# A change to a kernel

A Trainium2 kernel in raw Bass. Each change is traced through the code before it is run; then its result is given, and at the end why.

## The inputs

From the reference program:

~~~python
D_MODEL = 1024
BATCH = 1
SEQ = 256
DEPTH = 2
GRID_W = 64
CTX_LEN = 256
EPS = 1e-6
N_MOD = 6
HEAD_DIM = 64
N_Q_HEADS = 8
N_KV_HEADS = 2
Q_PER_KV = N_Q_HEADS // N_KV_HEADS
WINDOW = 128
ATTN_BLOCK = 128
BAND = 3 * ATTN_BLOCK
ROPE_BASE = 10000.0
FNET_GROUPS = 4
FNET_GROUP_DIM = 128
FNET_WIDTH = FNET_GROUPS * FNET_GROUP_DIM
HYENA_WIDTH = 512
HYENA_ORDER = 2
SHORT_CONV = 3
FILTER_EMB = 33
FILTER_BANDS = (FILTER_EMB - 1) // 2
FILTER_HIDDEN = 64
DECAY_TARGET = 1e-2
FAST_DECAY_PCT = 0.3
SLOW_DECAY_PCT = 1.5
ATTN_WIDTH = N_Q_HEADS * HEAD_DIM
KV_WIDTH = N_KV_HEADS * HEAD_DIM
N_BRANCHES = 3
Q_OFF = 0
K_OFF = Q_OFF + ATTN_WIDTH
V_OFF = K_OFF + KV_WIDTH
F_OFF = V_OFF + KV_WIDTH
H_OFF = F_OFF + FNET_WIDTH
G_OFF = H_OFF + (HYENA_ORDER + 1) * HYENA_WIDTH
IN_WIDTH = G_OFF + N_BRANCHES * D_MODEL
N_EXPERTS = 16
N_GROUPS = 4
EXPERTS_PER_GROUP = N_EXPERTS // N_GROUPS
TOP_K = 2
EXPERT_FF = 1024
EXPERT_BLOCK = 128
~~~

The reference program's inputs, by name, type and shape:

~~~text
x: float32 [1, 256, 1024]
c: float32 [1, 1024]
ctx: float32 [1, 256, 1024]
c_ctx: float32 [1024]
w_mod: float32 [2, 1024, 6144]
b_mod: float32 [2, 6144]
norm_mix: float32 [2, 1024]
norm_ffn: float32 [2, 1024]
w_in: float32 [2, 1024, 5888]
attn_sink: float32 [2, 8]
conv_w: float32 [2, 3, 1536]
conv_b: float32 [2, 1536]
filt_w1: float32 [2, 33, 64]
filt_b1: float32 [2, 64]
filt_freq: float32 [2, 64]
filt_w2: float32 [2, 64, 64]
filt_b2: float32 [2, 64]
filt_w3: float32 [2, 64, 2048]
hyena_bias: float32 [2, 2, 512]
w_branch_attn: float32 [2, 512, 1024]
w_branch_fnet: float32 [2, 512, 1024]
w_branch_hyena: float32 [2, 512, 1024]
w_out: float32 [2, 1024, 1024]
w_router: float32 [1024, 16]
b_router: float32 [16]
w_exp_gate: float32 [2, 16, 1024, 1024]
w_exp_up: float32 [2, 16, 1024, 1024]
w_exp_down: float32 [2, 16, 1024, 1024]
norm_final: float32 [1024]
~~~

## The kernel

This version passes the check below. Parts that the changes do not touch are left out, as marked.

~~~python
from contextlib import ExitStack
import numpy as np
import concourse.bass as bass
from concourse import mybir
F32 = mybir.dt.float32
F32R = mybir.dt.float32r
I32 = mybir.dt.int32
ALU = mybir.AluOpType
ACT = mybir.ActivationFunctionType
AX = mybir.AxisListType
P = 128
D = 1024
KB = D // P
SEQ = 256
DEPTH = 2
HD = 64
NH = 8
NKV = 2
NE = 16
EPS = 1e-6
HY = 512
CH = 512
SLOT = KB * CH
HALF = SLOT // 2
# ... lines 25 to 31 stand in the diff
W_OFF = {"q": 0, "kv": 512, "f": 768, "v": 1280, "x1": 1792, "x2": 2304, "ga": 2816, "gf": 3840, "gh": 4864}
ROWS_PER_PART = 64
# ... lines 34 to 36 left out
TWO_PI = (6.28125, 0.0019350051879882812, 3.019915981956753e-07)
# ... lines 38 to 64 left out
    T = tokens_of(l)
    out = [("row", 0), ("row", 1)] if l == 0 else [("row", 0)]
    for tb in T:
# ... lines 68 to 83 left out
    T = tokens_of(l)
# ... lines 85 to 95 left out
        for tb in T:
            job("act", "in", l, c, tb)
        for tb in late_rows(l) if c == "x2" else ():
            for half in range(2):
                job("dve", "hT", l, 0, tb, half)
    for tb in T:
        job("act", "in", l, "q", tb)
    for tb in range(4):
        job("act", "in", l, "kv", tb)
    for tb in T:
        job("act", "in", l, "f", tb)
    for tb in range(4):
        job("act", "kT", l, tb)
    for tb in T:
# ... lines 110 to 135 left out
    for tb in T:
# ... lines 137 to 144 left out
    for tb in T:
        for half in range(2):
# ... lines 147 to 171 left out
GROUPS = [(l, part) for l in range(DEPTH) for part in range(3)]
# ... lines 173 to 205 left out
    half = np.pi * (np.outer(255 - 2 * p, 2 * f + 1) % 2048) / 1024
# ... lines 207 to 213 left out
        cols = slice(32 * i, 32 * (i + 1))
# ... lines 215 to 225 left out
def hybrid_kernel(nc, A, out):
# ... lines 227 to 237 left out
    TAKEN, seen = {}, {"act": 0, "dve": 0}
    for n in order:
        seen[taker[n]] += 1
        TAKEN[n] = seen[taker[n]]
# ... lines 242 to 248 left out
        last = tokens_of(l)[-1]
# ... lines 250 to 262 left out
        for key, _, _ in mix[n_mix:until]:
# ... lines 264 to 273 left out
    with ctx:
        def sb(name, shape, dt=F32):
            return ctx.enter_context(nc.sbuf_tensor(name, shape, dt))
        def sem(name):
            return ctx.enter_context(nc.semaphore(name))
        bank = [ctx.enter_context(nc.psum_tensor(f"bank{i}", [P, 512], F32)) for i in range(8)]
# ... lines 280 to 288 left out
        mixed = sb("mixed", [P, 7168])
# ... lines 290 to 300 left out
        M = 3 * SLOT
        def lent(a, n):
            return ring[:, M + a:M + a + n]
# ... lines 304 to 311 left out
        merged = lent(0, 4096).rearrange("p (t n) -> p t n", t=4)
        spectra = lent(6144, 4096).rearrange("p (o b n) -> p o b n", o=2, b=4)
        made_spectra = [spectra, mixed[:, 0:4096].rearrange("p (o b n) -> p o b n", o=2, b=4)]
        hstages = [lent(at, 1024).rearrange("p (i n) -> p i n", i=2) for at in (6144, 4096)]
        gate_half = [lent(at, 2048).rearrange("p (t n) -> p t n", t=4) for at in (10240, 8192)]
        merge_tmp = lent(7168, 512)
        out_tmp = lent(7680, 512)
        hid = [a.rearrange("p (i n) -> p i n", i=4) for a in (lent(11264, 1024), mixed[:, 2560:3584])]
        pq = lent(11264, 1024).rearrange("p (i n) -> p i n", i=2)
        w3 = [mixed[:, at:at + 1024].rearrange("p (o n) -> p o n", o=2) for at in (0, 6144)]
        decay = [t.rearrange("p (i n) -> p i n", i=2) for t in (mixed[:, 1024:2048], work[:, 6144:7168])]
        feats = [mixed[0:33, 2304:2560], work[0:33, 7168:7424]]
        w1 = [mixed[0:33, 2048:2112], work[0:33, 7424:7488]]
        w2 = [mixed[0:64, 2112:2240], work[0:64, 7488:7616]]
# ... lines 326 to 350 left out
        end_a = ring[:, 0:HALF].rearrange("p (i n) -> p i n", i=2)
        end_b = ring[:, HALF:2 * HALF].rearrange("p (i n) -> p i n", i=2)
# ... lines 353 to 362 left out
        xs = mixed[:, 0:2048].rearrange("p (i n) -> p i n", i=2)
        place = [mixed[:, at:at + 512].rearrange("p (t n) -> p t n", t=4) for at in (0, 3072)]
        slot_no = mixed[:, 512:640]
        silu = mixed[:, 4096:5120].rearrange("p (i n) -> p i n", i=2)
        hexp = mixed[:, 5120:6144].rearrange("p (i n) -> p i n", i=2)
        ys = work[:, 2048:4096].rearrange("p (i n) -> p i n", i=2)
# ... lines 369 to 372 left out
        w_hi = parts("w_hi", [P, N_SPLIT, HALF], ring_at + 4 * M)
        w_lo = parts("w_lo", [P, N_SPLIT, HALF], ring_at + 4 * (M + N_SPLIT * HALF))
        hexpT_hi = parts("hexpT_hi", [P, 2, KB, P], hT_at)
        hexpT_lo = parts("hexpT_lo", [P, 2, KB, P], hT_at + 4 * 2048)
        xsT_hi = parts("xsT_hi", [P, 2, KB, P], mixed_at + 4 * 2048)
        xsT_lo = parts("xsT_lo", [P, 2, KB, P], work_at)
# ... lines 379 to 409 left out
        w_tok = sb("w_tok", [P, 2, 4])
# ... lines 411 to 416 left out
        pace = fcol[:, 0, 0:2]
# ... lines 418 to 429 left out
        slot_loaded = [sem(f"slot_loaded{i}") for i in range(6)]
# ... lines 431 to 442 left out
        mm_done = sem("mm_done")
# ... lines 444 to 450 stand in the diff
        ab_loaded = sem("ab_loaded")
# ... lines 452 to 456 left out
        rows_ready = sem("rows_ready")
# ... lines 458 to 504 left out
        xt_lo = sem("xt_lo")
        hi_done = sem("hi_done")
        lo_done = sem("lo_done")
        w_used = sem("w_used")
        silu_done = sem("silu_done")
        h_done = sem("h_done")
        ht_mm = sem("ht_mm")
        ht_hi = sem("ht_hi")
        ht_lo = sem("ht_lo")
        ys_took = sem("ys_took")
        ys_stored = [sem(f"ys_stored{i}") for i in range(2)]
        got_loaded = [sem(f"got_loaded{i}") for i in range(4)]
        got_ready = sem("got_ready")
        combined = sem("combined")
# ... lines 519 to 521 left out
        zero_rows_stored = sem("zero_rows_stored")
        last_shared = sem("last_shared")
# ... lines 524 to 533 stand in the diff
        SQUARES = [0, 4, 8, 12, 14]
        ROOTS = [0, 1, 5, 7, 9]
        ROWS_AT = {(0, 0): 0, (0, 1): 4, (1, 0): 8, (1, 1): 12}
# ... lines 537 to 547 left out
        def unit_src(u):
            l, part = GROUPS[u // KB]
# ... lines 550 to 555 left out
        def slot(s, cols=CH):
            return ring[:, s * SLOT:s * SLOT + KB * cols].rearrange("p (k n) -> p k n", k=KB)
        def quarter_w(l, name, e, q):
            rows = slice(2 * P * q, 2 * P * (q + 1))
            if isinstance(e, int):
                return A[name][l, e, rows, :].rearrange("(k p) n -> p k n", k=2)
            return A[name][l, bass.ds(e, 1), rows, :].rearrange("o (k p) n -> p (o k) n", k=2)
        def quarter(key, q):
            cols = 256 if key[0] == "in" and key[2] == "kv" else CH
# ... lines 565 to 569 left out
        def high_of(key, q):
            if key[0] == "o" and key[2] == 1:
                return o_hi[:, (q + 2) % 4, :]
# ... lines 573 to 578 stand in the diff
        def ready_at(e, p):
            if isinstance(e, int):
                p = p - 8 if e == NE else p
                return (PER_EXPERT * e - 4 if e else 0) + p + 1
            return e * PER_EXPERT + (p - 3)
        def position(e, p):
            if isinstance(e, int) and e == 0:
                return p
            return (p + 2 - (8 if isinstance(e, int) and e == NE else 0)) % N_RAW
# ... lines 588 to 601 left out
        def _(sp):
# ... lines 603 to 637 left out
            for l in range(DEPTH):
# ... lines 639 to 684 left out
                def load(e, p):
                    i = position(e, p) % N_RAW
                    if isinstance(e, int) and e == 0 and p < N_RAW:
                        wait_place(i)
                        if i // 2 == 2:
# ... lines 690 to 704 stand in the diff
                    owner[i] = (lo_done, (l + 1) * PER_LAYER - N_RAW + i + 1)
                o = over[l]
                sp.wait_ge(dve_took, TAKEN[("tot", l)])
                busiest = sp.value_load(most[0:1, 0:1], min_val=0, max_val=512)
                with sp.If(busiest > P):
                    sp.wait_ge(w_used, (l + 1) * PER_LAYER)
# ... lines 711 to 732 left out
        def _(pool):
# ... lines 734 to 800 left out
            for l in range(DEPTH):
# ... lines 802 to 884 left out
                for e in range(2, NE + 2 if l + 1 < DEPTH else NE + 1):
                    if e < NE:
                        pool.wait_ge(xt_mm, 2 * (Lb + e - 1))
# ... lines 888 to 890 left out
                    if e == 2 and l + 1 < DEPTH:
                        for dst, src in filter_weights(l + 1):
                            pool.dma_start(dst, src).then_inc(filt_loaded[l + 1], 16)
# ... lines 894 to 900 stand in the diff
                    pool.dma_start(ys_rows[:, e - 2, :], ys[:, e % 2, :]).then_inc(ys_stored[e % 2], 16)
                o = over[l]
                def gather_end(done):
                    for k, tb in enumerate(T):
# ... lines 905 to 909 left out
                    if done:
                        pool.wait_ge(o["got"], 32 * len(T))
                        for k, tb in enumerate(T):
                            for i2, got in ((0, end_a), (1, end_b)):
                                pool.indirect_dma_start(got[:, k, :], None, ys_over[l][:, :],
                                                        bass.IndirectOffsetOnAxis(ap=idx_beyond[:, i2, tb:tb + 1], axis=0),
                                                        bounds_check=P * m_over - 1, oob_is_err=False)\
                                    .then_inc(o["got"], 16)
                        pool.wait_ge(o["got"], 64 * len(T))
# ... lines 919 to 934 stand in the diff
                            k = pool.snap(b * NE + e)
                            pool.dma_start(idx_over[:, :], over_rows[:, bass.ds(k, 1)]).then_inc(o["idx"], 16)
                            pool.wait_ge(o["idx"], k * 16 + 16)
                            pool.wait_ge(o["pace"], k * 2 + 1)
                            nc.gpsimd.tensor_tensor(pace, pace, pace, ALU.subtract).then_inc(o["pace"], 1)
                            pool.indirect_dma_start(xs[:, 0, :], None, h2_of[l][:, :],
                                                    bass.IndirectOffsetOnAxis(ap=idx_over[:, 0:1], axis=0))\
                                .then_inc(o["xs"], 16)
                            pool.wait_ge(o["ys"], k + 1)
                            pool.wait_ge(o["pace"], k * 2 + 2)
                            nc.gpsimd.tensor_tensor(pace, pace, pace, ALU.subtract).then_inc(o["pace"], 1)
# ... lines 946 to 991 left out
        def _(act):
# ... lines 993 to 1060 left out
            def filter_step(l, g):
                if g < 2:
                    rows = slice(0, 64 if g == 0 else P)
                    act.wait_ge(sin_in, 2 * l + g + 1)
                    nc.scalar.activation(hid[l][rows, 2 + g, :], hid[l][rows, 0, :], ACT.Sin).then_inc(sin_out, 1)
                if g in (2, 3):
                    o = g - 2
                    for sign in (1, 0):
                        for tt in range(2):
                            act.wait_ge(dve_took, TAKEN[("f3", l, o, sign, tt)])
                            nc.scalar.activation(filt_abs[l][o][sign][:, tt, :], filt_pm[l][o][:, sign, tt, :], ACT.Abs)\
                                .then_inc(diff_abs, 1)
                if g in (5, 7):
                    o = g // 7
                    b = take(("fr", l, o))
                    nc.scalar.activation(rnorm[l][o], b[:, :], ACT.Copy).then_inc(act_took, 1)
# ... lines 1077 to 1085 left out
            for l in range(DEPTH):
# ... lines 1087 to 1262 left out
                Wb = l * PER_LAYER
                def high(e, p):
                    pos = position(e, p)
                    i = pos % N_RAW
                    if isinstance(e, int):
                        n = ready_at(e, p) - 1
                        act.wait_ge(slot_loaded[i], 16 * (loaded[i] + n // N_RAW + 1))
                    else:
                        act.wait_ge(slot_loaded[i], e * 32 + 16 * (loaded[i] + (p - 4 - i) // N_RAW + 1))
                    if isinstance(e, int) and ready_at(e, p) <= N_SPLIT:
                        act.wait_ge(dve_took, TAKEN[("o", l, 1, T[-1])])
                    else:
                        act.wait_ge(w_used, ready_at(e, p) + (Wb - N_SPLIT))
                    nc.scalar.activation(w_hi[:, pos % N_SPLIT, :], raw(i), ACT.Copy).then_inc(hi_done, 1)
# ... lines 1277 to 1284 left out
                def take_xs(e, par):
                    for half in range(2):
                        act.wait_ge(xt_mm, e * 2 + (2 * Lb + half + 1))
                        nc.scalar.activation(xsT_hi[:, par, 4 * half:4 * half + 4, :],
                                             bank[turned_at(e) + half][:, :].rearrange("p (k n) -> p k n", k=4), ACT.Copy)\
                            .then_inc(xt_hi, 1)
                def take_h(e, par):
                    for half in range(2):
                        act.wait_ge(ht_mm, e * 2 + (2 * Lb + half + 1))
# ... lines 1294 to 1299 stand in the diff
                        for b in range(2):
                            act.wait_ge(h2_stored[b], 16 * (T_BEFORE[l] + len(T)) // 2)
                    if not (isinstance(e, int) and e + Lb == 0):
                        act.wait_ge(h_done, e * 2 + 2 * Lb)
                    for n in range(2):
                        nc.scalar.activation(silu[:, n, :], bank[2 + 2 * n][:, :], ACT.Silu).then_inc(silu_done, 1)
                def expert(e, par):
                    for p in range(turns(e)):
# ... lines 1308 to 1311 left out
                        if isinstance(e, int) and e == 1 and p == 4:
                            take_h(0, 0)
                            if l + 1 == DEPTH:
                                act.wait_ge(last_mm, 1)
                                nc.scalar.activation(last_turned, bank[0][:, 0:2 * P].rearrange("p (t n) -> p t n", t=2),
                                                     ACT.Copy).then_inc(last_kept, 1)
                        if p == 4:
                            gate(e)
                        if isinstance(e, int) and e == 0:
                            if p == 5:
# ... lines 1322 to 1334 stand in the diff
                with act.Fori(1, NE // 2 - 1) as i:
# ... lines 1336 to 1366 stand in the diff
                    for _ in split_high(("in", l + 1, "v")):
                        pass
                    for g in (2, 3):
                        filter_step(l + 1, g)
                    weigh(l, early_blocks(l), GOT_EARLY[l])
                    filter_step(l + 1, 5)
                    squares(2 * (l + 1), range(2), lambda k: act.wait_ge(combined, T_BEFORE[l] + k + 1))
# ... lines 1374 to 1381 left out
        def _(dve):
            steps = [0]
            took = [0]
            def link(ins):
                steps[0] += 1
                ins.then_inc(dve_step, 1)
                dve.wait_ge(dve_step, steps[0])
# ... lines 1389 to 1393 left out
            def TT(o, a, b, op):
                return nc.vector.tensor_tensor(o, a, b, op)
            def modulation(g):
                part = GROUPS[g][1]
                rows, scale = group_stage(g)
# ... lines 1399 to 1410 left out
            def add_unit(l, br, kind, q):
# ... lines 1412 to 1415 left out
                src, loaded, v = unit_at(u)
# ... lines 1417 to 1421 left out
                for i, to in enumerate(unit_sums[g]):
                    by = c_act[:, k, i:i + 1]
                    if k == 0:
                        ins = nc.vector.tensor_scalar(to, src, by, None, ALU.mult)
                    else:
                        dve.wait_ge(unit_added, ADDED[u - 1] - len(unit_sums[g]) + i + 1)
# ... lines 1428 to 1433 stand in the diff
                    b = bank[EARLY_BANK - n]
                h0, h1 = hid[l][rows, 0, :], hid[l][rows, 1, :]
# ... lines 1436 to 1447 stand in the diff
                    nc.vector.tensor_scalar(hid[l][:, 2, :], hid[l][:, 3, :], side, None, ALU.mult).then_inc(hid_ready, 1)
# ... lines 1449 to 1478 left out
            def filter_step(l, g):
                if g < 2:
                    hidden_layer(l, g)
                elif g in (2, 3):
                    for _ in taps(l, g - 2):
                        pass
                elif g in (4, 6):
                    tap_norm(l, g // 6)
                else:
                    tap_spectra(l, g // 7)
# ... lines 1489 to 1557 left out
            def late_norm(l, low):
                inverse_rms(2 * l, 2, 2, 1)
                dve.wait_ge(ab_second, 64)
                for tb in late_rows(l):
                    next(low)
# ... lines 1563 to 1580 stand in the diff
                dve.wait_ge(got_loaded[k], 32 * (l + 1))
                dve.wait_ge(scaled, T_BEFORE[l] + k + 1)
# ... lines 1583 to 1586 left out
                TT(x[:, tb, :], x[:, tb, :], gb, ALU.add).then_inc(combined, 1)
# ... lines 1588 to 1607 left out
            for l in range(DEPTH):
                T = tokens_of(l)
                nt = len(T)
                def convolve(c):
                    i = 3 * T_BEFORE[l] + c * nt
                    dve.wait_ge(convw_loaded[c % 2], 32 * ((2 * l + c // 2 if c % 2 == 0 else l) + 1))
                    for tb in T:
                        dve.wait_ge(stage_loaded[i % 2], 48 * (i // 2 + 1))
                        st = stage[:, i % 2, :, :]
# ... lines 1617 to 1869 left out
                def low(e, p):
                    pos = position(e, p)
                    dve.wait_ge(hi_done, ready_at(e, p) + Wb)
                    TT(w_lo[:, pos % N_SPLIT, :], raw(pos % N_RAW), w_hi[:, pos % N_SPLIT, :].bitcast(F32),
                       ALU.subtract).then_inc(lo_done, 1)
# ... lines 1875 to 1936 left out
                def shares():
# ... lines 1938 to 1960 left out
                    for i2 in range(2):
# ... lines 1962 to 1965 left out
                                                       op1=ALU.add).then_inc(weighed, 1)
# ... lines 1967 to 1988 stand in the diff
                    if not (isinstance(e, int) and e + Lb == 0):
                        dve.wait_ge(ht_mm, e * 2 + 2 * Lb)
                    for n in range(2):
                        TT(hexp[:, n, :], bank[3 + 2 * n][:, :], silu[:, n, :], ALU.mult).then_inc(h_done, 1)
                def low_of(bk, hi, lo, half, par, made, out_sem, v):
                    dve.wait_ge(made, v)
                    part = slice(4 * half, 4 * half + 4)
                    TT(lo[:, par, part, :], bk[:, :].rearrange("p (k n) -> p k n", k=4),
                       hi[:, par, part, :].bitcast(F32), ALU.subtract).then_inc(out_sem, 1)
                def low_xs(e, par):
                    for half in range(2):
                        low_of(bank[turned_at(e) + half], xsT_hi, xsT_lo, half, par, xt_hi, xt_lo, e * 2 + (2 * Lb + half + 1))
# ... lines 2001 to 2003 left out
                def expert(e, par, beside=()):
                    for p in range(turns(e)):
# ... lines 2006 to 2015 left out
                        if isinstance(e, int) and e == 0:
                            if p == 5:
# ... lines 2018 to 2025 stand in the diff
                if l + 1 == DEPTH:
                    dve.wait_ge(g_loaded, 16 * (2 * l + 2))
                expert(0, 0, shares())
                for e in range(1, 4):
                    expert(e, e % 2)
                with dve.Fori(2, NE // 2 - 1) as i:
# ... lines 2032 to 2046 stand in the diff
                with dve.If(busiest > P):
                    dve.wait_ge(ys_stored[0], 8 * (Lb + NE))
                    with dve.Fori(0, OVER_BLOCKS[l] * NE) as k:
# ... lines 2050 to 2054 left out
                        for n in range(2):
                            t = gated(ys[:, 0, n * CH:(n + 1) * CH], n)
# ... lines 2057 to 2062 stand in the diff
                    for _ in low:
                        next(made)
# ... lines 2065 to 2074 left out
                    modulated(hrow[:, 0, :], 0, 0)
                    filter_step(l + 1, 7)
# ... lines 2077 to 2084 stand in the diff
                nc.vector.scalar_tensor_tensor(out=final_rows[:, tb, :], in0=x[:, tb, :], scalar=stat[:, 3, tb:tb + 1],
                                               in1=final_w, op0=ALU.mult, op1=ALU.mult).then_inc(final_ready, 1)
        @block.tensor
        def _(pe):
# ... lines 2089 to 2097 left out
            def mm(o, a, b, first, last):
                return nc.tensor.matmul(o, a, b, start=first, stop=last)
# ... lines 2100 to 2102 left out
            def turn(dst, src, n):
                for j in range(n):
                    ins = nc.tensor.transpose(dst[:, j * P:(j + 1) * P], src[:, j * P:(j + 1) * P], ident)
                return ins
            unit = [0]
            def modulation():
# ... lines 2109 to 2111 left out
                src, loaded, v = unit_at(u)
# ... lines 2113 to 2189 left out
            for l in range(DEPTH):
# ... lines 2191 to 2435 left out
                def turn_xs(e, par):
                    if isinstance(e, int):
                        pe.wait_ge(xs_loaded[par], 16 * ((NE // 2 - 1 + par) * l + e // 2 + par))
                    else:
                        pe.wait_ge(xs_loaded[par], (e - par) * 8 + 16 * ((NE // 2 - 1 + par) * l + par))
                    at = turned_at(e)
                    if at:
                        pe.wait_ge(h_done, e * 2 + 2 * Lb)
                    for half in range(2):
                        turn(bank[at + half], xs[:, par, half * 512:(half + 1) * 512], 4).then_inc(xt_mm, 1)
# ... lines 2446 to 2460 left out
                def product(bk, hi, lo, e, p, par):
                    pe.wait_ge(lo_done, ready_at(e, p) + Wb)
                    i = position(e, p) % N_SPLIT
                    for k in range(2):
                        kk = 2 * (p % 4) + k
                        first = p % 4 == 0 and k == 0
                        for n in range(2):
                            cols = slice(k * D + n * CH, k * D + (n + 1) * CH)
                            mm(bk[n][:, :], hi[:, par, kk, :], w_hi[:, i, cols], first, False)
                            mm(bk[n][:, :], hi[:, par, kk, :], w_lo[:, i, cols], False, False)
                        for n in range(2):
                            cols = slice(k * D + n * CH, k * D + (n + 1) * CH)
                            ins = mm(bk[n][:, :], lo[:, par, kk, :], w_hi[:, i, cols], False, p % 4 == 3 and k == 1)
                    ins.then_inc(w_used, 1)
# ... lines 2475 to 2487 left out
                def down(e, par, part):
                    pe.wait_ge(ht_lo, e * 2 + (2 * Lb + 2))
                    at = down_at(e)
                    if at:
                        pe.wait_ge(h_done, 2 * (Lb + NE))
                    elif not (isinstance(e, int) and e + Lb == 0):
                        pe.wait_ge(ys_took, e * 2 + 2 * Lb)
                    if l + 1 == DEPTH and isinstance(e, int) and e == 0:
                        pe.wait_ge(last_kept, 1)
                    for p in (8 + 2 * part, 9 + 2 * part):
                        product((bank[at], bank[at + 1]), hexpT_hi, hexpT_lo, e + 1, p, par)
                def turn_h(e):
                    for half in range(2):
# ... lines 2501 to 2503 left out
                        turn(bank[6 + half], hexp[:, half, :], 4).then_inc(ht_mm, 1)
                def turn_last():
                    if l + 1 == DEPTH:
                        pe.wait_ge(last_shared, nt)
                        pe.wait_ge(xt_lo, 2 * Lb + 4)
                        for k in range(nt):
                            ins = turn(bank[0][:, k * P:(k + 1) * P], last_share[:, k, :], 1)
# ... lines 2511 to 2535 stand in the diff
                if l + 1 < DEPTH:
                    pe.wait_ge(ys_took, 2 * (Lb + NE))
                with pe.If(busiest > P):
                    if l + 1 == DEPTH:
                        pe.wait_ge(ys_took, 2 * (Lb + NE))
                    with pe.Fori(0, OVER_BLOCKS[l] * NE) as k:
# ... lines 2542 to 2549 stand in the diff
                                t = mm(bank[2 + c][:, :], over_xT[:, kk, :], slot(c)[:, kk, :], kk == 0, kk == KB - 1)
                        t.then_inc(o["gu"], 1)
# ... lines 2552 to 2559 stand in the diff
                        t.then_inc(o["d"], 1)
                    pe.wait_ge(o["ys"], OVER_BLOCKS[l] * NE)
# ... lines 2562 to 2604 left out
    for half, pos in ((0, t // 64), (1, t % 64)):
# ... lines 2606 to 2654 left out
~~~

## The check

Each version is built for the chip and then run in the instruction-level simulator with its race detector on. The run must end, and the outputs must be finite and agree with the reference within bounds. A version can fail by a data race, a semaphore race, a deadlock, NaN or inf, wrong values, a read of memory that it has not written, or a refusal by the build. The simulator fills memory that was never written with NaN and refuses most reads of bytes that still belong to an earlier tile.

## Change 1, to the kernel above

~~~diff
--- before.py
+++ after.py
@@ -25,7 +25,7 @@
 N_RAW, N_SPLIT = 6, 3
 N_BANK = 7
 MOD_BANK = 7
-EARLY_BANK = 5
+EARLY_BANK = 7
 UNIT = 4 * CH
 PER_EXPERT = 12
 PER_LAYER = PER_EXPERT * NE
@@ -444,7 +444,6 @@
         act_took = sem("act_took")
         dve_took = sem("dve_took")
         dve_step = sem("dve_step")
-        act_step = sem("act_step")
         mod_stored = sem("mod_stored")
         zero_ready = sem("zero_ready")
         zero_stored = sem("zero_stored")
@@ -524,10 +523,12 @@
         last_mm = sem("last_mm")
         last_kept = sem("last_kept")
         last_placed = sem("last_placed")
-        last_added = sem("last_added")
+        first_half = sem("first_half")
+        summed = [sem(f"summed{k}") for k in range(2)]
+        shared = sem("shared")
         out_stored = sem("out_stored")
-        over = [{n: sem(f"over{l}_{n}") for n in ("w", "idx", "xs", "xt", "xe", "gu", "s", "h", "ht", "he", "d", "ys",
-                                                  "st", "got", "pace")} for l in range(DEPTH)]
+        over = [{n: sem(f"over{l}_{n}") for n in ("w", "idx", "xs", "t", "e", "gu", "s", "h", "d", "ys", "st", "got",
+                                                  "pace")} for l in range(DEPTH)]
         ctx.enter_context(nc.allow_non_contiguous_dma(reason="small vectors laid along the partitions"))
         block = ctx.enter_context(nc.Block())
         T_BEFORE = [0, 4]
@@ -573,6 +574,14 @@
             return m_hi[:, q, :]
         def raw(i):
             return ring[:, i * HALF:(i + 1) * HALF]
+        def half_w(l, name, e, h, n):
+            rows = slice(h * CH, (h + 1) * CH)
+            return A[name][l, e, rows, n * CH:(n + 1) * CH].rearrange("(k p) n -> p k n", k=4)
+        def last_piece(l, p):
+            e = NE - 1
+            if 4 <= p < 8:
+                return quarter_w(l, "w_exp_down", e - 1, p - 4), 2
+            return half_w(l, EXPERT_W[p // 2 % 2], e, p % 2, p // 8), 4
         EXPERT_CHUNKS = (("w_exp_gate", 0), ("w_exp_up", 0), ("w_exp_gate", 1), ("w_exp_up", 1),
                          ("w_exp_down", 0), ("w_exp_down", 1))
         EXPERT_W = ("w_exp_gate", "w_exp_up", "w_exp_down")
@@ -690,15 +699,19 @@
                             sp.wait_ge(mm_done, DONE[("o", l, 1, tokens_of(l)[-1])])
                     else:
                         sp.wait_ge(lo_done, ready_at(e, p) + (l * PER_LAYER - N_RAW))
-                    sp.dma_start(raw(i).rearrange("p (k n) -> p k n", k=2), quarter_w(l, EXPERT_W[p // 4], e if p < 8 else e - 1, p % 4))\
-                        .then_inc(slot_loaded[i], 16)
+                    if isinstance(e, int) and e == NE - 1:
+                        src, k = last_piece(l, p)
+                    else:
+                        src, k = quarter_w(l, EXPERT_W[p // 4], e if p < 8 else e - 1, p % 4), 2
+                    sp.dma_start(raw(i).rearrange("p (k n) -> p k n", k=k), src).then_inc(slot_loaded[i], 16)
                 def turn(e):
                     for p in range(turns(e)):
                         load(e, p)
                 turn(0)
                 turn(1)
-                with sp.Fori(2, NE) as e:
+                with sp.Fori(2, NE - 1) as e:
                     turn(e)
+                turn(NE - 1)
                 for p in range(8, PER_EXPERT):
                     load(NE, p)
                 for i in range(N_RAW):
@@ -894,7 +907,7 @@
                         for dst, src in tap_weights(l + 1):
                             pool.dma_start(dst, src).then_inc(taps_loaded[l + 1], 16)
                     if e == NE + 1:
-                        pool.wait_ge(w_used, ready_at(NE - 1, 7) + l * PER_LAYER)
+                        pool.wait_ge(w_used, ready_at(NE - 1, 11) + l * PER_LAYER)
                         pool.dma_start(B_bc[:, 0, :], mod_dram[l + 1, 0, 0, :].partition_broadcast(P)).then_inc(ab_loaded, 16)
                         pool.dma_start(A_bc[:, 0, :], mod_dram[l + 1, 0, 1, :].partition_broadcast(P)).then_inc(ab_loaded, 16)
                     pool.wait_ge(ys_took, 2 * (Lb + e - 1))
@@ -919,16 +932,24 @@
                 if l + 1 == DEPTH:
                     pool.wait_ge(zero_rows_stored, 16)
                     pool.wait_ge(lo_done, (l + 1) * PER_LAYER - 4)
-                    pool.wait_ge(w_used, (l + 1) * PER_LAYER - 4)
                     pool.wait_ge(ys_stored[1], 8 * (Lb + NE) - 16)
                     pool.wait_ge(ys_stored[0], 8 * (Lb + NE))
                     gather_end(False)
+                    pool.wait_ge(got_loaded[1], 32 * (l + 1))
+                    pool.wait_ge(rows_ready, ROWS_AT[l, 1] + len(T))
+                    a1, b1 = end_a[:, 1, :], end_b[:, 1, :]
+                    nc.gpsimd.tensor_scalar(a1, a1, w_tok[:, 0, 1:2], None, ALU.mult).then_inc(shared, 1)
+                    nc.gpsimd.tensor_scalar(b1, b1, w_tok[:, 1, 1:2], None, ALU.mult).then_inc(shared, 1)
+                    pool.wait_ge(shared, 2)
+                    nc.gpsimd.tensor_tensor(a1, a1, b1, ALU.add).then_inc(summed[1], 1)
+                    pool.wait_ge(summed[1], 1)
+                    nc.gpsimd.tensor_tensor(a1, a1, x[:, 1, :], ALU.add).then_inc(summed[1], 1)
                 pool.wait_ge(dve_took, TAKEN[("tot", l)])
                 busiest = pool.value_load(most[0:1, 0:1], min_val=0, max_val=512)
                 with pool.If(busiest > P):
                     if l + 1 == DEPTH:
-                        for k in range(len(T)):
-                            pool.wait_ge(got_loaded[k], 32 * (l + 1))
+                        pool.wait_ge(summed[0], 2)
+                        pool.wait_ge(summed[1], 2)
                     nc.gpsimd.tensor_tensor(pace, pace, pace, ALU.subtract).then_inc(o["pace"], 1)
                     with pool.Fori(0, OVER_BLOCKS[l]) as b:
                         with pool.Fori(0, NE) as e:
@@ -1294,6 +1315,31 @@
                         nc.scalar.activation(hexpT_hi[:, par, 4 * half:4 * half + 4, :],
                                              bank[6 + half][:, :].rearrange("p (k n) -> p k n", k=4), ACT.Copy)\
                             .then_inc(ht_hi, 1)
+                def last_gate(n):
+                    act.wait_ge(w_used, ready_at(NE - 1, 8 * n + 1) + Wb)
+                    act.wait_ge(h_done, 2 * (Lb + NE - 1))
+                    nc.scalar.activation(silu[:, n, :], bank[2 + 2 * n][:, :], ACT.Silu).then_inc(silu_done, 1)
+                def last_h(half):
+                    act.wait_ge(ht_mm, 2 * (Lb + NE - 1) + half + 1)
+                    nc.scalar.activation(hexpT_hi[:, 1, 4 * half:4 * half + 4, :],
+                                         bank[6 + half][:, :].rearrange("p (k n) -> p k n", k=4), ACT.Copy).then_inc(ht_hi, 1)
+                def last_expert():
+                    for p in range(PER_EXPERT):
+                        if p + 2 < PER_EXPERT:
+                            high(NE - 1, p + 2)
+                        else:
+                            high(NE, 8 + p + 2 - PER_EXPERT)
+                        if p == 2:
+                            last_gate(0)
+                        if p == 6:
+                            last_h(0)
+                        if p == 8 and l + 1 < DEPTH:
+                            filter_step(l + 1, 0)
+                        if p == 10:
+                            last_gate(1)
+                    high(NE, 10)
+                    last_h(1)
+                    high(NE, 11)
                 def gate(e):
                     act.wait_ge(w_used, ready_at(e, 3) + Wb)
                     if isinstance(e, int) and e == 0:
@@ -1322,13 +1368,9 @@
                                 take_xs(1, 1)
                         elif p == 9:
                             take_h(e, par)
-                            if not (isinstance(e, int) and e == NE - 1):
-                                take_xs(e + 1, 1 - par)
+                            take_xs(e + 1, 1 - par)
                 def high_next(e, p):
-                    if isinstance(e, int) and e == NE - 1:
-                        high(NE, 8 + p)
-                    else:
-                        high(e + 1, p)
+                    high(e + 1, p)
                 take_xs(0, 0)
                 expert(0, 0)
                 expert(1, 1)
@@ -1336,31 +1378,28 @@
                     expert(i * 2, 0)
                     expert(i * 2 + 1, 1)
                 expert(NE - 2, 0)
-                expert(NE - 1, 1)
-                high(NE, 10)
-                high(NE, 11)
+                last_expert()
                 if l + 1 < DEPTH:
-                    filter_step(l + 1, 0)
                     filter_step(l + 1, 1)
                 o = over[l]
                 act.wait_ge(dve_took, TAKEN[("tot", l)])
                 busiest = act.value_load(most[0:1, 0:1], min_val=0, max_val=512)
                 with act.If(busiest > P):
                     with act.Fori(0, OVER_BLOCKS[l] * NE) as k:
-                        act.wait_ge(o["xt"], k + 1)
+                        act.wait_ge(o["t"], k * 2 + 1)
                         for half in range(2):
                             t = nc.scalar.activation(over_xT[:, 4 * half:4 * half + 4, :],
                                                      bank[2 + half][:, :].rearrange("p (k n) -> p k n", k=4), ACT.Copy)
-                        t.then_inc(o["xe"], 1)
+                        t.then_inc(o["e"], 1)
                         act.wait_ge(o["gu"], k + 1)
                         for n in range(2):
                             t = nc.scalar.activation(silu[:, n, :], bank[2 + 2 * n][:, :], ACT.Silu)
                         t.then_inc(o["s"], 1)
-                        act.wait_ge(o["ht"], k + 1)
+                        act.wait_ge(o["t"], k * 2 + 2)
                         for half in range(2):
                             t = nc.scalar.activation(over_hT[:, 4 * half:4 * half + 4, :],
                                                      bank[6 + half][:, :].rearrange("p (k n) -> p k n", k=4), ACT.Copy)
-                        t.then_inc(o["he"], 1)
+                        t.then_inc(o["e"], 1)
                     act.wait_ge(o["d"], OVER_BLOCKS[l] * NE)
                 if l + 1 < DEPTH:
                     act.wait_ge(lo_done, (l + 1) * PER_LAYER)
@@ -1428,6 +1467,9 @@
                         ins = nc.vector.scalar_tensor_tensor(out=to, in0=src, scalar=by, in1=to, op0=ALU.mult, op1=ALU.add)
                     ins.then_inc(unit_added, 1)
             def hidden_layer(l, n):
+                for _ in hidden_steps(l, n):
+                    pass
+            def hidden_steps(l, n):
                 rows = slice(0, 64 if n == 0 else P)
                 b = take(("fl", l, n + 1))
                 if l:
@@ -1436,12 +1478,17 @@
                 nc.vector.tensor_scalar(h0, b[rows, 0:SEQ], fcol[rows, l, 2 * n:2 * n + 1], fcol[rows, l, 1:2],
                                         ALU.add, ALU.mult).then_inc(dve_took, 1)
                 dve.wait_ge(dve_took, took[0])
+                yield
                 link(nc.vector.tensor_scalar(h1, h0, INV_2PI, MAGIC, ALU.mult, ALU.add))
                 link(nc.vector.tensor_scalar(h1, h1, -MAGIC, None, ALU.add))
+                yield
                 for part in TWO_PI:
                     link(nc.vector.scalar_tensor_tensor(out=h0, in0=h1, scalar=-part, in1=h0, op0=ALU.mult,
                                                         op1=ALU.add))
+                    if part == TWO_PI[1]:
+                        yield
                 nc.vector.tensor_scalar(h0, h0, PI, -PI, ALU.min, ALU.max).then_inc(sin_in, 1)
+                yield
                 dve.wait_ge(sin_out, 2 * l + n + 1)
                 if n:
                     link(nc.vector.memset(hid[l][64:P, 3, 0:1], 0.0))
@@ -1563,18 +1610,20 @@
                     dve.wait_ge(mm_done, DONE[("hT", l, 0, tb - 2, 1)])
                     modulated(hrow[:, tb % 2, :], tb, tb)
             def add_last(l, k, tb):
+                dve.wait_ge(summed[k], 2)
                 for n in range(2):
+                    cols = slice(n * CH, (n + 1) * CH)
                     dve.wait_ge(last_placed, 2 * k + n + 1)
-                    xt = x[:, tb, n * CH:(n + 1) * CH]
-                    TT(xt, xt, bank[4 + 2 * k + n][:, :], ALU.add).then_inc(last_added, 1)
-                dve.wait_ge(last_added, 2 * k + 2)
-            def combine_last(l, k, tb):
-                dve.wait_ge(got_loaded[k], 32 * (l + 1))
-                link(nc.vector.scalar_tensor_tensor(out=x[:, tb, :], in0=end_a[:, k, :], scalar=w_tok[:, 0, k:k + 1],
-                                                    in1=x[:, tb, :], op0=ALU.mult, op1=ALU.add))
-                nc.vector.scalar_tensor_tensor(out=x[:, tb, :], in0=end_b[:, k, :], scalar=w_tok[:, 1, k:k + 1],
-                                               in1=x[:, tb, :], op0=ALU.mult, op1=ALU.add).then_inc(combined, 1)
+                    ins = TT(x[:, tb, cols], end_a[:, k, cols], bank[4 + 2 * k + n][:, :], ALU.add)
+                ins.then_inc(combined, 1)
                 dve.wait_ge(combined, T_BEFORE[l] + k + 1)
+            def sum_rows(k, done, v):
+                nc.vector.scalar_tensor_tensor(out=end_a[:, k, :], in0=end_a[:, k, :], scalar=w_tok[:, 0, k:k + 1],
+                                               in1=x[:, k, :], op0=ALU.mult, op1=ALU.add).then_inc(done, 1)
+                dve.wait_ge(done, v + 1)
+                nc.vector.scalar_tensor_tensor(out=end_a[:, k, :], in0=end_b[:, k, :], scalar=w_tok[:, 1, k:k + 1],
+                                               in1=end_a[:, k, :], op0=ALU.mult, op1=ALU.add).then_inc(done, 1)
+                dve.wait_ge(done, v + 2)
             def combine(l, k, tb):
                 dve.wait_ge(g_loaded, 16 * (2 * l + 2))
                 dve.wait_ge(got_ready, GOT_EARLY[l] if tb in early_blocks(l) else GOT_LATE[l])
@@ -1967,22 +2016,53 @@
                         dve.wait_ge(weighed, 2 * l + i2 + 1)
                     yield
                 def low_next(e, p):
-                    if isinstance(e, int) and e == NE - 1:
-                        low(NE, 8 + p)
-                    else:
-                        low(e + 1, p)
+                    low(e + 1, p)
                 def gated(out, n, at=0):
                     if l + 1 < DEPTH:
                         return nc.vector.tensor_copy(out, bank[at + n][:, :])
                     return TT(out, bank[at + n][:, :], G_bc[:, 0, n * CH:(n + 1) * CH], ALU.mult)
-                def take_ys(e, par):
-                    dve.wait_ge(w_used, ready_at(e + 1, 11) + Wb)
+                def take_ys(e, par, halves=(0, 1)):
+                    before_last = isinstance(e, int) and e == NE - 2
+                    if isinstance(e, int) and e == NE - 1 and halves == (0,):
+                        dve.wait_ge(first_half, l + 1)
+                    else:
+                        dve.wait_ge(w_used, ready_at(e + 1, 7 if before_last else 11) + Wb)
                     if l + 1 == DEPTH and isinstance(e, int) and e == 1:
                         dve.wait_ge(zero_rows_stored, 16)
                     if not (isinstance(e, int) and e < 2):
                         dve.wait_ge(ys_stored[par], (e - par) * 8 + 8 * Lb)
-                    for n in range(2):
+                    for n in halves:
                         gated(ys[:, par, n * CH:(n + 1) * CH], n, down_at(e)).then_inc(ys_took, 1)
+                def last_hidden(n):
+                    dve.wait_ge(silu_done, 2 * (Lb + NE - 1) + n + 1)
+                    dve.wait_ge(w_used, ready_at(NE - 1, 8 * n + 3) + Wb)
+                    dve.wait_ge(ht_mm, 2 * (Lb + NE - 1))
+                    TT(hexp[:, n, :], bank[3 + 2 * n][:, :], silu[:, n, :], ALU.mult).then_inc(h_done, 1)
+                def last_low_h(half):
+                    low_of(bank[6 + half], hexpT_hi, hexpT_lo, half, 1, ht_hi, ht_lo, 2 * (Lb + NE - 1) + half + 1)
+                def last_expert():
+                    first_layer = hidden_steps(l + 1, 0) if l + 1 < DEPTH else iter(())
+                    for p in range(PER_EXPERT):
+                        if p + 2 < PER_EXPERT:
+                            low(NE - 1, p + 2)
+                        else:
+                            low(NE, 8 + p + 2 - PER_EXPERT)
+                        if p == 1:
+                            take_ys(NE - 3, 1)
+                        if p in (2, 3, 5, 7):
+                            next(first_layer, None)
+                        if p == 4:
+                            last_hidden(0)
+                        if p == 6:
+                            last_low_h(0)
+                        if p in (8, 9):
+                            take_ys(NE - 2, 0, (p - 8,))
+                    last_hidden(1)
+                    low(NE, 10)
+                    last_low_h(1)
+                    low(NE, 11)
+                    for _ in first_layer:
+                        pass
                 def hidden(e):
                     dve.wait_ge(silu_done, e * 2 + (2 * Lb + 2))
                     dve.wait_ge(w_used, ready_at(e, 7) + Wb)
@@ -2018,8 +2098,7 @@
                                 low_xs(1, 1)
                         elif p == 9:
                             low_h(e, par)
-                            if not (isinstance(e, int) and e == NE - 1):
-                                low_xs(e + 1, 1 - par)
+                            low_xs(e + 1, 1 - par)
                         if isinstance(e, int) and e == 1 and p == 4:
                             low_h(0, 0)
                 low_xs(0, 0)
@@ -2032,15 +2111,14 @@
                     expert(i * 2, 0)
                     expert(i * 2 + 1, 1)
                 expert(NE - 2, 0)
-                expert(NE - 1, 1)
-                take_ys(NE - 2, 0)
-                low(NE, 10)
-                low(NE, 11)
-                if l + 1 < DEPTH:
-                    filter_step(l + 1, 0)
-                take_ys(NE - 1, 1)
+                last_expert()
                 if l + 1 < DEPTH:
                     filter_step(l + 1, 1)
+                else:
+                    dve.wait_ge(got_loaded[0], 32 * (l + 1))
+                    sum_rows(0, summed[0], 0)
+                for n in range(2):
+                    take_ys(NE - 1, 1, (n,))
                 o = over[l]
                 dve.wait_ge(dve_took, TAKEN[("tot", l)])
                 busiest = dve.value_load(most[0:1, 0:1], min_val=0, max_val=512)
@@ -2057,6 +2135,8 @@
                         t.then_inc(o["ys"], 1)
                     if l + 1 == DEPTH:
                         dve.wait_ge(got_ready, GOT_EARLY[l])
+                        for k in range(nt):
+                            sum_rows(k, summed[k], 2)
                 if l + 1 < DEPTH:
                     low = split_low(("in", l + 1, "v"))
                     made = taps(l + 1, 0)
@@ -2077,8 +2157,6 @@
                 else:
                     for k, tb in enumerate(T):
                         add_last(l, k, tb)
-                    for k, tb in enumerate(T):
-                        combine_last(l, k, tb)
             dve.wait_ge(final_loaded, 16)
             for tb in range(2):
                 inverse_rms(4, tb, 1, tb)
@@ -2511,25 +2589,70 @@
                         ins.then_inc(last_mm, 1)
                 place_first()
                 gate_up(0, 0)
-                def expert(e, par, last=False):
+                def expert(e, par):
                     gate_up(e, par)
                     down(e - 1, 1 - par, 0)
                     turn_h(e)
-                    if not last:
-                        turn_xs(e + 1, 1 - par)
-                    elif l + 1 < DEPTH:
+                    turn_xs(e + 1, 1 - par)
+                    down(e - 1, 1 - par, 1)
+                def half_product(bk, p):
+                    pe.wait_ge(lo_done, ready_at(NE - 1, p) + Wb)
+                    i = position(NE - 1, p) % N_SPLIT
+                    for k in range(4):
+                        kk = 4 * (p % 2) + k
+                        cols = slice(k * CH, (k + 1) * CH)
+                        mm(bk[:, :], xsT_hi[:, 1, kk, :], w_hi[:, i, cols], kk == 0, False)
+                        mm(bk[:, :], xsT_hi[:, 1, kk, :], w_lo[:, i, cols], False, False)
+                        ins = mm(bk[:, :], xsT_lo[:, 1, kk, :], w_hi[:, i, cols], False, kk == KB - 1)
+                    ins.then_inc(w_used, 1)
+                def last_turn_h(half):
+                    pe.wait_ge(h_done, 2 * (Lb + NE - 1) + half + 1)
+                    pe.wait_ge(ht_lo, 2 * (Lb + NE - 2) + half + 1)
+                    turn(bank[6 + half], hexp[:, half, :], 4).then_inc(ht_mm, 1)
+                def last_product():
+                    pe.wait_ge(lo_done, ready_at(NE, 11) + Wb)
+                    i = position(NE, 11) % N_SPLIT
+                    for n in range(2):
+                        for k in range(2):
+                            cols = slice(k * D + n * CH, k * D + (n + 1) * CH)
+                            mm(bank[2 + n][:, :], hexpT_hi[:, 1, 6 + k, :], w_hi[:, i, cols], False, False)
+                            mm(bank[2 + n][:, :], hexpT_hi[:, 1, 6 + k, :], w_lo[:, i, cols], False, False)
+                            ins = mm(bank[2 + n][:, :], hexpT_lo[:, 1, 6 + k, :], w_hi[:, i, cols], False, k == 1)
+                        ins.then_inc(w_used if n else first_half, 1)
+                def last_expert():
+                    if l + 1 < DEPTH:
+                        pe.wait_ge(ht_lo, 2 * (Lb + NE - 1))
                         filter_step(l + 1, 0)
-                    down(e - 1, 1 - par, 1)
+                    pe.wait_ge(xt_lo, 2 * (Lb + NE))
+                    for p in range(4):
+                        half_product(bank[2 + p // 2], p)
+                    pe.wait_ge(ht_lo, 2 * (Lb + NE - 1))
+                    pe.wait_ge(ys_took, 2 * (Lb + NE - 2))
+                    for p in range(4, 8):
+                        product((bank[0], bank[1]), hexpT_hi, hexpT_lo, NE - 1, p, 0)
+                        if p == 5:
+                            last_turn_h(0)
+                    for p in range(8, PER_EXPERT):
+                        half_product(bank[4 + (p - 8) // 2], p)
+                        if p == 9 and l + 1 < DEPTH:
+                            pe.wait_ge(ht_lo, 2 * (Lb + NE) - 1)
+                            filter_step(l + 1, 1)
+                    pe.wait_ge(ht_lo, 2 * (Lb + NE) - 1)
+                    pe.wait_ge(h_done, 2 * (Lb + NE) - 1)
+                    product((bank[2], bank[3]), hexpT_hi, hexpT_lo, NE, 8, 1)
+                    if l + 1 < DEPTH:
+                        pe.wait_ge(dve_took, TAKEN[("fl", l + 1, 1)])
+                    last_turn_h(1)
+                    product((bank[2], bank[3]), hexpT_hi, hexpT_lo, NE, 9, 1)
+                    pe.wait_ge(ht_lo, 2 * (Lb + NE))
+                    product((bank[2], bank[3]), hexpT_hi, hexpT_lo, NE, 10, 1)
+                    last_product()
                 expert(1, 1)
                 with pe.Fori(0, NE // 2 - 2) as i:
                     expert(i * 2 + 2, 0)
                     expert(i * 2 + 3, 1)
                 expert(NE - 2, 0)
-                expert(NE - 1, 1, last=True)
-                down(NE - 1, 1, 0)
-                down(NE - 1, 1, 1)
-                if l + 1 < DEPTH:
-                    filter_step(l + 1, 1)
+                last_expert()
                 o = over[l]
                 pe.wait_ge(dve_took, TAKEN[("tot", l)])
                 busiest = pe.value_load(most[0:1, 0:1], min_val=0, max_val=512)
@@ -2542,8 +2665,8 @@
                         pe.wait_ge(o["xs"], k * 16 + 16)
                         for half in range(2):
                             t = turn(bank[2 + half], xs[:, 0, half * 512:(half + 1) * 512], 4)
-                        t.then_inc(o["xt"], 1)
-                        pe.wait_ge(o["xe"], k + 1)
+                        t.then_inc(o["t"], 1)
+                        pe.wait_ge(o["e"], k * 2 + 1)
                         pe.wait_ge(o["w"], k * 96 + 96)
                         for c in range(4):
                             for kk in range(KB):
@@ -2552,8 +2675,8 @@
                         pe.wait_ge(o["h"], k + 1)
                         for half in range(2):
                             t = turn(bank[6 + half], hexp[:, half, :], 4)
-                        t.then_inc(o["ht"], 1)
-                        pe.wait_ge(o["he"], k + 1)
+                        t.then_inc(o["t"], 1)
+                        pe.wait_ge(o["e"], k * 2 + 2)
                         for n in range(2):
                             for kk in range(KB):
                                 t = mm(bank[n][:, :], over_hT[:, kk, :], slot(4 + n)[:, kk, :], kk == 0, kk == KB - 1)
~~~

### Trace

1. Hunks in order.
- `EARLY_BANK` goes 5 to 7, so the layer-1 filter steps use `bank[7 - n]`.
- Semaphores: `act_step` and `last_added` go; `first_half`, `summed`, `shared` come; the `over` names merge into `t` and `e`.
- `half_w` and `last_piece` give new weight pieces for expert 15; sync runs `Fori(2, NE - 1)` and then `turn(NE - 1)`.
- Pool: its last waits change, and it sums `end_a[:, 1]`, `end_b[:, 1]` and `x[:, 1]`.
- ACT: `last_gate`, `last_h`, `last_expert`; `filter_step(l + 1, 0)` moves to p == 8 of expert 15.
- DVE: `hidden_steps` becomes a generator; `last_hidden`, `last_low_h`, `last_expert`, `sum_rows`; `take_ys` gets halves.
- PE: `half_product`, `last_turn_h`, `last_product`, `last_expert` on banks 0 to 7, `w_used` and `first_half`.
- Overflow loop: counts `k * 2 + 1` and `k * 2 + 2`.

2. Piece counts. `ready_at(15, p)` is 180 - 4 + p + 1 = 177 + p, that is 177 to 188; `ready_at(16, 8..11)` is 189 to 192. PE increments `w_used` four times for p 0 to 3, four for p 4 to 7, four for p 8 to 11, three in the `product` calls and once in `last_product` (n = 1; n = 0 goes to `first_half`). That is 16, ending at 192 = `PER_LAYER`. The counts agree.

3. Shapes. `half_w` takes 512 rows by 512 columns, viewed [128, 4, 512] = 2048 elements = `HALF`, matching `raw(i)` split with k=4. `last_piece`: p 0,1 are gate n=0, p 2,3 up n=0, p 8,9 gate n=1, p 10,11 up n=1, and 4 to 7 are down rows of expert 14. `half_product` uses `kk = 4 * (p % 2) + k`, which is row block h*4 + k. Banks 2, 3, 4, 5 match `bank[2 + 2 * n]` for silu and `bank[3 + 2 * n]` for the up side. This holds.

4. Is there a deadlock in expert 15? ACT at p == 2 has issued `high(15, 4)` (needs `w_used` 178) and `last_gate(0)` (178). DVE at p == 4 has `low(15, 6)` (its high needs 180) and `last_hidden(0)` needs 180. PE turns half 0 after p = 5, needing that `h_done`. ACT at p == 6 issues `high(15, 8)` (needs 182, met by p = 5) and then `last_h(0)`. DVE at p == 6 makes `last_low_h(0)`. PE at p == 9 waits for `ht_lo` 2*(Lb+16)-1, which that step supplies. No cycle appears.

5. Filter layer banks. PE's `filter_step(l + 1, 0)` waits for `ht_lo` 2*(Lb+15), so DVE, and ACT before it, have finished expert 14's banks 6 and 7. Bank 7 is then free. `last_turn_h(1)` rewrites bank 7 after `TAKEN[("fl", l + 1, 1)]`. `filter_step(l + 1, 1)` in bank 6 waits until half 0 is consumed. PE's `filter_step` body is left out, but the visible guards cover those banks.

6. The filter work also writes SBUF earlier than before. Where does it land? For l = 0 the calls are for layer 1, so `hid[1]` is `mixed[:, 2560:3584]` split in four of 256 columns: index 0 at 2560, 1 at 2816, 2 at 3072, 3 at 3328. The turned inputs are `xsT_hi = parts("xsT_hi", [P, 2, KB, P], mixed_at + 4 * 2048)`. `mixed` is F32, and `w_lo`'s offset `4 * (M + N_SPLIT * HALF)` shows 4-byte elements in such parts. So `xsT_hi` covers columns 2048 to 4096: par 0 is 2048 to 3072, par 1 is 3072 to 4096, and kk is 128 columns each. `hid[1]` overlaps it.

7. DVE's part: `h0` and `h1` (indices 0 and 1, columns 2560 to 3072) lie in par 0, expert 14's rows. The first write follows `take(("fl", ...))`, a result PE issues after expert 14's gate and up products; the Trainium skill's TensorE page says matmuls start and complete in program order. Those reads are over, and expert 15 uses par 1. This part is clean.

8. ACT's part: `nc.scalar.activation(hid[l][rows, 2 + g, :], hid[l][rows, 0, :], ACT.Sin)` with g = 0 writes `hid[1][0:64, 2, :]`, columns 3072 to 3328. That is `xsT_hi[0:64, 1, 0:2, :]`: par 1, kk 0 and 1. Expert 15 has par 1 (`take_xs(e + 1, 1 - par)` from expert 14 with par 0), and `half_product` reads `xsT_hi[:, 1, kk, :]`.

9. When does that write go, against those reads? ACT at p == 8 first issues `high(15, 10)`, which waits for `w_used` 187 - 3 = 184 (piece 7 done). Then the Sin waits for `sin_in` 2*1 + 0 + 1 = 3, given by DVE's fourth `next(first_layer)` at p == 7, after `low(15, 9)`. Neither waits for `w_used` 185 or later. PE reads kk 0 to 3 again at p = 8 (count 185) and p = 10 (count 187). `half_product(…, 8)` waits only for `lo_done` 185, made by DVE at its p == 6. Nothing orders the Sin write against PE's read at p = 8.

10. Could an earlier version have made this safe? The removed lines placed ACT's `filter_step(l + 1, 0)` after `high(NE, 11)`, which waits for `w_used` 192 - 3 = 189, past every gate and up product (188). That wait went away with the move. No other line in ACT's `last_expert` before p == 8 supplies it.

11. Values as well: PE runs `filter_step(l + 1, 1)` after p = 9, whose input is the Sin output. Its wait is left out, but if it waits for that output, p = 10 then reads kk 0 and 1 already holding sines, so expert 15's second up half would be wrong. The race at p = 8 stands without that assumption.

12. Remaining places. Pool drops a `w_used` wait before filling `end_a`, `end_b` (raw slots 0 and 1). It keeps `lo_done` 188, counted within the layer, and raw is read only by ACT and DVE, so that closes. Pool's three ops on `a1` and `b1` are all in SBUF, with waits on `shared` 2 and `summed[1]` 1. DVE's `add_last` has one PSUM input. Overflow counts `t` and `e` rise two a trip: at k = 0, 1 and 2. The counts close, and so do the sums where the overflow branch is not taken.

13. Weighing: the one fault found is in layer 0. ACT's Sin output overwrites expert 15's turned inputs while PE may still read them, two engines on the same SBUF bytes with no ordering wait. The race detector is expected to report it before any comparison of values; wrong values would be the consequence behind it. The forecast is a data race.

Verdict before the run: it fails with a data race (chance of passing: 5 in 100).

### Result

The version read memory that it had not written, or went out of bounds.

~~~text
RuntimeError: Attempt to read data for sbuf tensor xsT_hi_53 (id: 16) accessed memory that's potentially conflicting with
  - mixed (line 276, 
~~~

## Trying a fix

Steps 8, 9 and 11 found this: the message's `xsT_hi` read meets `mixed` bytes from the Sin (the rest is cut off). The Sin must follow `w_used` 187; ACT's `high(NE, 9)` supplies that at p == 11, so PE's consumer moves after piece 11.

~~~diff
--- before.py
+++ after.py
@@ -1334,5 +1334,5 @@
                         if p == 6:
                             last_h(0)
-                        if p == 8 and l + 1 < DEPTH:
+                        if p == 11 and l + 1 < DEPTH:
                             filter_step(l + 1, 0)
                         if p == 10:
@@ -2635,5 +2635,5 @@
                     for p in range(8, PER_EXPERT):
                         half_product(bank[4 + (p - 8) // 2], p)
-                        if p == 9 and l + 1 < DEPTH:
+                        if p == 11 and l + 1 < DEPTH:
                             pe.wait_ge(ht_lo, 2 * (Lb + NE) - 1)
                             filter_step(l + 1, 1)
~~~

`high(NE, 9)` waits for 190 - 3 = 187, so the Sin follows the last reads of kk 0 and 1 at p = 10. PE reaches its second filter layer with all twelve pieces issued, and ACT needs nothing later for the Sin, so no cycle appears. All counts and bank guards stay. The remaining risk is the left-out body of PE's `filter_step`, or another fault hidden behind this one. Chance of passing: 77 in 100.

The patched version passed the check.

The run confirms that waiting for `w_used` 187 ends the refusal; the patched version was not run on a chip. The patch cures the fault, at the price of the Sin's overlap with pieces 8 to 10 of expert 15 and of PE's second filter layer between pieces 9 and 10. That PE's layer consumes the Sin is a guess at a left-out body, and its move was not tested alone. If the guess is right and the layer waits for the Sin, the second hunk is needed: left after piece 9, PE would wait for the Sin while the Sin waits for piece 10, which is a deadlock.

## Why change 1 failed

The deciding rule comes from the check's description: the simulator refuses most reads, under one tensor's name, of bytes that were last written under another's. `mixed` and `xsT_hi` are two names for the same columns, so scratch in `hid[1]` may be written only after the last read of those same bytes through `xsT_hi`; other columns of `xsT_hi` may still be read later, as piece 11 reads kk 4 to 7 in the patched version.

Before the change, the Sin's place after `high(NE, 11)`, with its wait for 189, protected those reads. A chip could be harmed too: nothing printed orders the early Sin before or after piece 8's read, so sines can enter expert 15's products (not run).

The trace in hindsight. Steps 6 to 11 reached the real cause. Their numbers stand on a recount, with one note: step 10's 188 is the new order's count; in the removed order the last gate and up piece was 184, and 189 is past both.

Step 13 went wrong: "The race detector is expected to report it before any comparison of values". It weighed a race only against wrong values and left out the simulator's other checks. Step 6 already had both names on the same bytes, and step 11 already considered a read at p = 10 after the Sin. The check's own text says that the simulator "refuses most reads of bytes that still belong to an earlier tile". A write under one name followed by a PE read under the other is that case, so the refused read was foreseeable as the first report.

Step 12 miscounts in "Pool's three ops on `a1` and `b1`": the diff has four, two scalings and two additions. The waits that it names stand.

The trace named no second fault, and the patched version's pass showed none; step 11's wrong values are a consequence of the same overlap.

To carry over. When work is moved earlier, check its scratch columns against every separately named tensor laid over the same address and still to be read. Where the write and the read use different names, expect this simulator's ownership check to be able to report before the race detector.
